# A change to a kernel

A Trainium2 kernel in raw Bass. Each change is traced through the code before it is run; then its result is given, and at the end why.

## The inputs

From the reference program:

~~~python
D_MODEL = 1024
BATCH = 1
SEQ = 256
DEPTH = 2
GRID_W = 64
CTX_LEN = 256
N_Q_HEADS = 8
N_KV_HEADS = 2
HEAD_DIM = 64
ATTN_WIDTH = N_Q_HEADS * HEAD_DIM
KV_WIDTH = N_KV_HEADS * HEAD_DIM
Q_BLOCK = 128
ROPE_THETA = 10000.0
POOL_WINDOWS = (2, 4, 8, 16)
N_POOL_GROUPS = 4
POOL_GROUP_DIM = 128
POOL_WIDTH = N_POOL_GROUPS * POOL_GROUP_DIM
MIX_IN_WIDTH = ATTN_WIDTH + 2 * KV_WIDTH + POOL_WIDTH
MIX_OUT_WIDTH = ATTN_WIDTH + POOL_WIDTH
CONV_WIDTH = D_MODEL
CONV_K = 3
N_EXPERTS = 16
EXPERT_FF = 1024
CAPACITY_FACTOR = 2
NORM_EPS = 1e-6
DEEPNORM_ALPHA = (2 * DEPTH) ** 0.25
DEEPNORM_BETA = (8 * DEPTH) ** -0.25
H_A = 8
NOPE = 64
ROPE_D = 32
V_A = 64
Q_LORA = 256
KV_LORA = 128
W_A = H_A * V_A
H_B = 8
HD_B = 64
W_B = H_B * HD_B
H_C = 8
HD_C = 64
W_C = H_C * HD_C
DECAY_LORA = 64
AAA_LORA = 64
MV_LORA = 32
SHIFT_COLS = 3 * W_C + DECAY_LORA + AAA_LORA
RWKV_DECAY_SCALE = 0.606531
GN_EPS = 64e-5
EPS = 1e-6
NEG_INF = -1e30
IN_COLS = sum(IN_SIZES)
def setup_inputs(seed=0):
    out = dict(first_inputs(seed))
    for name, value in second_inputs(seed + 1).items():
        if name != "x":
            out[name + "_2"] = value
    return out
def setup_inputs(seed=0):
    import zlib
    import numpy as np
    out = dict(_drawn_inputs(seed))
    spreads = {}
    factors = {'ctx': 8.0,
     'c_ctx': 3.175,
     'b_mod': 5.926,
     'q_norm_g': 8.0,
     'k_norm_g': 8.0,
     'pool_scale': 8.0,
     'mla_qa_g_2': 8.0,
     'mla_kva_g_2': 8.0,
     'mla_q_g_2': 8.0,
     'mla_knope_g_2': 8.0,
     'mla_krope_g_2': 8.0,
     'fox_q_g_2': 8.0,
     'fox_k_g_2': 8.0,
     'rwkv_k_k_2': 4.613,
     'rwkv_lnx_g_2': 6.202,
     'rwkv_lnx_b_2': 6.457}
    for name, (base, spread) in spreads.items():
        noise = np.random.default_rng([zlib.crc32(name.encode()), seed]).standard_normal(out[name].shape)
        drawn = base * np.exp(spread * noise) if base else spread * noise
        out[name] = __import__('jax').numpy.asarray(drawn.astype(out[name].dtype))
    for name, factor in factors.items():
        out[name] = (out[name] * factor).astype(out[name].dtype)
    return out
~~~

## The kernel

This version passes the check below. Parts that the changes do not touch are left out, as marked.

~~~python
from contextlib import ExitStack
import numpy as np
import concourse.bass as bass
from concourse import mybir
F32 = mybir.dt.float32
U32 = mybir.dt.uint32
ALU = mybir.AluOpType
ACT = mybir.ActivationFunctionType
AX_X = mybir.AxisListType.X
P = 128
T = 256
TT = T // P
D = 1024
KD = D // P
# ... lines 15 to 60 left out
def first_tables():
# ... lines 62 to 73 left out
    band = np.zeros((TT, P, 4, T))
# ... lines 75 to 150 left out
class Signal:
    def __init__(self, handle, marks):
        self.handle, self.marks, self.value, self.period = handle, marks, 0, 0
    def up(self, *key):
        self.value += 1
        self.marks[key] = self.value
        return self.handle, 1
# ... lines 158 to 161 left out
    def turn(self, g, *key):
        return self.handle, g * self.marks.get("period", 1) + self.marks.get(key, 1)
# ... lines 164 to 235 left out
def two_block_program(nc, w, out, marks, order):
# ... lines 237 to 251 left out
        before = latest.get(place[n])
# ... lines 253 to 262 left out
    with ExitStack() as ctx:
        def sb(name, cols, dt=F32):
            return ctx.enter_context(nc.sbuf_tensor(name, [P, cols], dt))
        ring = sb("ring", RING * SLOT)
        h_t = sb("h", TT * D)
        h = h_t[:, :].rearrange("p (a d) -> p a d", a=TT)
# ... lines 269 to 277 left out
        ps_t = ctx.enter_context(nc.psum_tensor("ps", [P, 8 * HALF], F32))
        def bank(b, n=HALF):
            return ps_t[:, b * HALF:b * HALF + n]
# ... lines 281 to 310 left out
        used = ctx.enter_context(nc.semaphore("weights_used"))
# ... lines 312 to 323 left out
        def consumed(key):
            return used, number[key] + 1
# ... lines 326 to 331 left out
        m0 = dict(mix=sc.take(2048, KD), pt=sc.take(1024, TT), q=sc.take(1024, 4), k=sc.take(512), v=sc.take(512, 4))
        m0["pooled"] = Scratch(sc.top).take(1024, 4)
        m0.update(prob=sc.take(1024, 2), prob_t=sc.take(1024, 2), stat=sc.take(64))
# ... lines 335 to 337 left out
        m0.update(ut=sc.take(2048, KD), uc=sc.take(2048, KD))
        m0.update(sq=sc.take(512), sd=sc.take(512), xn=sc.take(512), t1=sc.take(512), t2=sc.take(512))
# ... lines 340 to 344 left out
        ff = dict(xg=sc.take(1024, KD), hg=sc.take(1024), acc=sc.take(2048, TT), ht=sc.take(1024, KD), ye=sc.take(1024),
                  pick=sc.take(1024, TT), pick_g=sc.take(256, TT), put_g=sc.take(256), vals=sc.take(32), ex=sc.take(32, TT),
                  st=sc.take(16), idf=sc.take(32), cols=sc.take(8, 2), cols_g=sc.take(2, 2))
        pn = dict(t=ff["acc"], st=sc.take(24, TT), mv=sc.take(4, TT), rs=sc.take(4, TT))
        assert sc.top <= EXTRA, sc.top
        ff.update(wk=Scratch().take(256), di=Scratch(1024).take(512, E), dg=Scratch(1536).take(512, E), ut=Scratch(4096).take(2048, KD))
# ... lines 351 to 353 left out
        modcol_t = sb("modcol", 128)
        modcol = modcol_t[:, :].rearrange("p (l m k c) -> p l m k c", l=2, m=4, k=KD)
# ... lines 356 to 375 left out
        s2.update(rkv=sc.take(3072, 3, 4), wal=sc.take(256))
        raw0 = sc.top
        s2.update(raw=sc.take(2 * 4 * 257, 2, 4), diff=sc.take(1024, 4), vd=sc.take(256), nu=sc.take(1024, 4))
        v_first = gate_t[:, 0:1024].rearrange("p (j t) -> p j t", j=4)
        merged = ln_t[:, :].rearrange("p (k t) -> p k t", k=KD)
        xn_tok = arena[:, 4096:4096 + TT * D].rearrange("p (a d) -> p a d", a=TT)
# ... lines 382 to 387 left out
        rw.update(gb=sg.take(1024, 4, 2), gk=sg.take(1024, 4, 2))
        rw.update(eL=sc.take(512), kr=sc.take(1024, 2, 2, 2))
        b0 = sc.top
        rw.update(bt=sc.take(512, 2), kt=sc.take(512, 2), bh=sc.take(512, 2), kh=sc.take(512, 2), bonus=sc.take(512))
        rw.update(inv=sc.take(1024, 2, 2, 4))
        g0 = sc.top
        rw.update(prod=sc.take(512, 2, 4), lev0=sc.take(512, 4, 2), wk=sc.take(1024, 4, 2), v_tok=sc.take(512, 4, 2),
                  bh_tok=sc.take(512, 4, 2), kh_tok=sc.take(512, 4, 2), y=sc.take(512, 2), z=sc.take(512, 2),
                  odd=sc.take(256, 2, 2), even=sc.take(384, 3, 2), state=sc.take(256, 2, 2))
# ... lines 397 to 404 left out
        at2 = dict(oa=oa, ob=gate_t[:, D:2 * D].rearrange("p (j t) -> p j t", j=4), cq=sc.take(512, 2), ckv=sc.take(256),
                   q=sc.take(2048, 8), k=sc.take(2048, 8), v=sc.take(1024, TT), fq=sc.take(1024, 4), fk=sc.take(1024, 4),
                   fv=sc.take(1024, TT), sq=sc.take(1024, 2), sd=sc.take(1024, 2))
        ff_at = sc.top
        at2.update(xn=sc.take(512), t1=sc.take(512), t2=sc.take(512), score=sc.take(768, 2), prob=sc.take(768, 2),
                   prob_t=sc.take(768, 2), stat=sc.take(64), right=sc.take(256))
# ... lines 411 to 436 left out
        def weave_jobs(l):
            jobs = [(("in", l, n), i, at2[n][:, 2 * i:2 * i + 2]) for n in ("fq", "fk") for i in range(2)]
            jobs += [(("in", l, "fv"), a, at2["fv"][:, a]) for a in range(TT)]
# ... lines 440 to 487 left out
        def _(sp):
            n = 0
            while n < len(order):
                key, shape = order[n]
                if key[0] == "expert":
                    layer = key[1]
                    with sp.Fori(0, NG) as g:
                        for m in range(3 * KD):
                            i = n + m
                            sp.wait_ge(used, g * (3 * KD) + (i - WIDE + 1))
# ... lines 498 to 501 left out
                if occupant[n] is not None:
                    sp.wait_ge(used, occupant[n] + 1)
# ... lines 504 to 514 left out
            for a in range(TT):
                sp.wait_ge(*S("second_dve").at("residual", 1, a))
                sp.dma_start(out[0, a * P:(a + 1) * P], h[:, a]).then_inc(loaded("result")[0], 16)
            sp.wait_ge(*loaded("result", TT))
        @block.scalar
        def _(act):
# ... lines 521 to 529 left out
                act.wait_ge(*consumed(("mod", l, j)))
                if mod_before((l, j), 2):
                    act.wait_ge(*S("mod_pe").at("fold", *mod_before((l, j), 2)))
                A(parts[mod_half((l, j))], bank(mod_bank((l, j))), ACT.Copy).then_inc(*S("mod_act").up("part", l, j))
            def turned(name, dst, a, scale, bias):
                act.wait_ge(*S("turn_pe").at(name, a, 0))
                for k in range(4):
                    src = bank(4 + 2 * a)[:, k * P:(k + 1) * P]
                    if bias is None:
                        A(dst[:, k, a * P:(a + 1) * P], src, ACT.Copy, scale=scale(k)).then_inc(*S("turn_act").up(name, a, k))
                    else:
                        A(dst[:, k, a * P:(a + 1) * P], src, ACT.Identity, scale=scale(k), bias=bias(k)
                          ).then_inc(*S("turn_act").up(name, a, k))
            def norm(u, ready, x, rows, n, width, bufs, eps="eps"):
                Sn, Sp, Sv = S("norm_act"), S("norm_pe"), S("norm_dve")
                act.wait_ge(*ready)
                if u[-1] > 0:
                    act.wait_ge(*Sp.at("sum", u[:-1] + (u[-1] - 1,)))
                A(bufs["sq"][0:rows, 0:n], x, ACT.Square).then_inc(*Sn.up("sq", u))
                act.wait_ge(*Sp.at("sum", u))
                if u[-1] > 0:
                    act.wait_ge(*Sv.at("rs", u[:-1] + (u[-1] - 1,)))
                A(bufs["sd"][0:rows, 0:n], bank(2)[0:rows, 0:n], ACT.Sqrt, scale=1.0 / width,
                  bias=T1(eps)[0:rows]).then_inc(*Sn.up("sd", u))
            def attention0():
                Sa, Sp, Sv = S("att_act"), S("att_pe"), S("att_dve")
                st = m0["stat"]
                c = 0
                for w_ in range(10):
                    if w_ < 8:
                        for hh in range(2):
                            v = 2 * w_ + hh
                            act.wait_ge(*Sv.at("max", 0, w_))
                            if w_:
                                act.wait_ge(*Sp.at("turned", 0, v - 2))
                            A(m0["prob"][:, hh], bank(4 + hh), ACT.Exp, scale=0.125, bias=st[:, v:v + 1],
                              accum_out=st[:, 32 + v:33 + v]).then_inc(*Sa.up("exp", 0, v))
                    if w_ < len(MOD_STEPS):
                        for _ in range(MOD_STEPS[w_]):
                            mod_part(*MOD_GROUPS["attention"][c])
                            c += 1
                    if 1 <= w_ <= 8:
                        for hh in range(2):
                            v = 2 * (w_ - 1) + hh
                            act.wait_ge(*Sp.at("turned", 0, v))
                            if w_ >= 2:
                                act.wait_ge(*Sp.at("value", 0, w_ - 2))
                            A(m0["prob_t"][:, hh], bank((6, 3)[hh]), ACT.Copy).then_inc(*Sa.up("prob_t", 0, v))
            def post_norm(l, part, between):
                if (l, part) == (1, 1):
                    nc.scalar.preload_act_table_set(LN_EXP)
                for a in range(TT):
                    act.wait_ge(*S("post_dve").at("var", l, part, a))
                    if (l, part) == (1, 1):
                        A(pn["rs"][:, a, 0:1], pn["mv"][:, a, 1:2], ACT.Ln, bias=T1("eps")).then_inc(*S("post_act").up("log", l, part, a))
                        act.wait_ge(*S("post_act").at("log", l, part, a))
                        A(pn["rs"][:, a, 1:2], pn["rs"][:, a, 0:1], ACT.Exp, scale=-0.5).then_inc(*S("post_act").up("sd", l, part, a))
                    else:
                        A(pn["rs"][:, a, 0:1], pn["mv"][:, a, 1:2], ACT.Sqrt, bias=T1("eps")
                          ).then_inc(*S("post_act").up("sd", l, part, a))
                    between(a)
            def modulated(name, dst, l, m):
                return lambda a: turned(name, dst, a, lambda k: modcol[:, l, m + 1, k, 0:1], lambda k: modcol[:, l, m, k, 0:1])
            def ffn(l):
                Sa, Sp, Sv = S("ffn_act"), S("ffn_pe"), S("ffn_dve")
                act.wait_ge(*Sv.at("neg_max", l))
                for a in range(TT):
                    A(ff["ex"][:, a], bank(0)[:, a * E:(a + 1) * E], ACT.Exp, bias=ff["st"][:, 2 + a:3 + a],
                      accum_out=ff["st"][:, 4 + a:5 + a]).then_inc(*Sa.up("ex", l, a))
                Sx, Spx = S(f"expert{l}_act"), S(f"expert{l}_pe")
# ... lines 600 to 608 stand in the diff
                    for b in range(2):
                        act.wait_ge(*Spx.turn(g, "turned", b))
                        A(ff["ht"][:, 4 * b:4 * b + 4], bank(6 + b).rearrange("p (k n) -> p k n", k=4), ACT.Copy
                          ).then_inc(*Sx.up("ht", b))
                Sx.close_loop(NG)
            def layer_norm(l, a):
                Sa, st = S("second_act"), at2["stat"]
                if l and a == 0:
                    nc.scalar.preload_act_table_set(LN_EXP)
                act.wait_ge(*(S("second_dve").at("residual", l - 1, a) if l else S("post_dve").at("h", 1, 1, a)))
                A(xn_tok[:, a], h[:, a], ACT.Square, accum_out=st[:, 40 + a:41 + a]).then_inc(*Sa.up("square", l, a))
                act.wait_ge(*Sa.at("square", l, a))
                A(st[:, 42 + a:43 + a], st[:, 40 + a:41 + a], ACT.Ln, scale=1.0 / D, bias=T1("eps")).then_inc(*Sa.up("log_ms", l, a))
                act.wait_ge(*Sa.at("log_ms", l, a))
                A(st[:, 44 + a:45 + a], st[:, 42 + a:43 + a], ACT.Exp, scale=-0.5).then_inc(*Sa.up("root", l, a))
            def layer_turn(l, a):
                turned(f"sec{l}", s2["ht"], a, lambda k: PC(f"norm_g{l}", k), None)
            def second(l):
                Sa, Sp, Sv = S("second_act"), S("second_pe"), S("second_dve")
                if l:
                    for a in range(TT):
                        layer_norm(l, a)
                        layer_turn(l, a)
                else:
                    layer_turn(l, 1)
                for n in range(4):
                    act.wait_ge(*consumed(("in", l, "rkv", n) if n < 3 else ("in", l, "lora")))
                    act.wait_ge(*Sv.at("edge", l, n % 2))
                    if n >= 2:
                        act.wait_ge(*Sv.at("mixed", l, n - 2))
                    if n < 3:
                        src = ps_t[:, 2 * n * HALF:(2 * n + 2) * HALF].rearrange("p (j t) -> p j t", j=4)
                        A(s2["raw"][:, n % 2, :, 1:257], src, ACT.Copy).then_inc(*Sa.up("raw", l, n))
                    else:
                        A(s2["raw"][:, 1, 0, 1:257], bank(6, T), ACT.Copy).then_inc(*Sa.up("raw", l, n))
                nc.scalar.preload_act_table_set("sigmoid_and_others")
                act.wait_ge(*Sv.at("mixed", l, 3))
                A(s2["wal"][0:64], s2["wal"][0:64], ACT.Tanh).then_inc(*Sa.up("tanh", l))
                if l:
                    act.wait_ge(*Sp.at("v_down"))
                    A(s2["vd"][0:32], bank(2, T)[0:32], ACT.Copy).then_inc(*Sa.up("v_down"))
                    for j in range(4):
                        act.wait_ge(*Sp.at("v_up"))
                        A(s2["nu"][:, j], bank(4 + j // 2)[:, j % 2 * T:j % 2 * T + T], ACT.Sigmoid, bias=PC("v0", j)
                          ).then_inc(*Sa.up("nu", j))
                for p in range(2):
                    recurrence(l, p)
                attention_parts(l)
            def recurrence(l, p):
                Sa, Sp, Sv, So = S("rwkv_act"), S("rwkv_pe"), S("rwkv_dve"), S("rwkv_pool")
                K = (l, p)
                jobs = fill_jobs(l)
                def filled(point):
                    for n in range(filled_by(p, point - 1) if point else filled_by(p - 1, len(FILL_POINTS) - 1) if p else 0,
                                   filled_by(p, point)):
                        key, i, dst = jobs[n]
                        act.wait_ge(*(consumed(key) if i else S("fill_pe").at(l, n)))
                        src = bank(fill_bank(n)).rearrange("p (j t) -> p j t", j=2)
                        if key[2] == "merge":
                            A(dst, src, ACT.Tanh, scale=0.5).then_inc(*S("fill_act").up(l, n))
                        else:
                            A(dst, src, ACT.Silu).then_inc(*S("fill_act").up(l, n))
                if p:
                    nc.scalar.preload_act_table_set("sigmoid_and_others")
                act.wait_ge(*Sp.at("lora", *K))
                if p or l:
                    act.wait_ge(*Sv.at("o", *((l, p - 1) if p else (l - 1, 1))))
                if p == 0:
                    act.wait_ge(*(S("second_dve").at("blend", 1) if l else S("second_dve").at("mixed", 0, 3)))
                for jj in range(2):
# ... lines 679 to 688 left out
                A(rw["tmp"], rw["tmp"], ACT.Exp, scale=-0.5).then_inc(*Sa.up("kk_rs", *K))
                act.wait_ge(*Sv.at("exponents", *K))
                A(rw["eN"], rw["L"], ACT.Exp, scale=-1.0).then_inc(*Sa.up("eN", *K))
# ... lines 692 to 726 left out
                A(rw["tmp2"], bank(5), ACT.Ln, scale=1.0 / 64, bias=T1("gn_eps")).then_inc(*Sa.up("gn_log", *K))
                act.wait_ge(*Sa.at("gn_log", *K))
                A(rw["tmp2"], rw["tmp2"], ACT.Exp, scale=-0.5).then_inc(*Sa.up("gn_rs", *K))
                filled(16)
            def attention_parts(l):
# ... lines 732 to 739 left out
                def root(s):
# ... lines 741 to 747 left out
                    A(sd, bank(2 + s % 2, m)[r0:r1], ACT.Ln, scale=1.0 / width, bias=T1("eps")[r0:r1]).then_inc(*S("norm_act").up("log", u))
                    act.wait_ge(*S("norm_act").at("log", u))
                    A(sd, sd, ACT.Exp, scale=-0.5).then_inc(*S("norm_act").up("sd", u))
                def forget_gate():
# ... lines 752 to 755 left out
                    A(f, f, ACT.Exp, scale=-1.0).then_inc(*Sa.up("exp", l))
# ... lines 757 to 769 left out
            def woven(l, step):
                for n in range(woven_by(step - 1) if step > 0 else 0, woven_by(step) if step >= 0 else 0):
                    key, i, dst = weave_jobs(l)[n]
                    act.wait_ge(*(consumed(key) if i else S("weave_pe").at(l, n)))
                    if key[2] == "merge":
                        A(dst, bank(fill_bank(n)).rearrange("p (j t) -> p j t", j=2), ACT.Tanh, scale=0.5
# ... lines 776 to 780 left out
            def attention2(l):
# ... lines 782 to 784 left out
                for u in range(17):
                    if u < 16:
# ... lines 787 to 789 left out
                        for a in range(TT):
# ... lines 791 to 807 left out
            for i, (n, x) in enumerate((("x_t", "ut"), ("ctx_t", "uc"))):
                act.wait_ge(*loaded(n))
                for k in range(0, KD, 2):
                    A(m0[x][:, k], m0[x][:, k], ACT.Identity, scale=modcol[:, 0, 1, k, i:i + 1], bias=modcol[:, 0, 0, k, i:i + 1]
# ... lines 812 to 838 left out
        def _(pe):
            M = nc.tensor.matmul
            def mod_fold(l, j):
# ... lines 842 to 856 left out
                if summed:
                    mm.then_inc(used, 1)
                else:
                    mm.then_inc(*S("mod_pe").up("fold", l, j))
            def mod_chunk(l, j, fold=True):
# ... lines 862 to 873 left out
                mm.then_inc(used, 1)
# ... lines 875 to 880 left out
            def turn(name, src, a, ready):
                pe.wait_ge(*ready(a))
                for k in range(KD):
                    mm = nc.tensor.transpose(bank(4 + 2 * a + k // 4)[:, k % 4 * P:k % 4 * P + P], src[:, a, k * P:(k + 1) * P],
                                             T1("ident"))
                    if k % 4 == 3:
                        mm.then_inc(*S("turn_pe").up(name, a, k // 4))
# ... lines 888 to 911 left out
            def mixer0():
# ... lines 913 to 923 left out
                mm.then_inc(used, 1)
# ... lines 925 to 945 left out
                mm.then_inc(used, 1)
# ... lines 947 to 950 left out
                for a in range(TT):
# ... lines 952 to 956 left out
                mm.then_inc(used, 1)
# ... lines 958 to 1008 left out
            def pool0():
                Sp = S("pool_pe")
                band = T2("band").rearrange("p (a g t) -> p a g t", a=TT, g=4)
# ... lines 1012 to 1018 left out
                for g in range(4):
                    if g >= 2:
                        pe.wait_ge(*S("pool_act").at("mean", g - 2))
                    for a in range(TT):
# ... lines 1023 to 1028 left out
            def mix_out(l, mix, *ready):
# ... lines 1030 to 1033 left out
                for a in range(TT):
                    for j in range(2):
                        key = ("mix_out", l, j)
                        mm = project(bank(2 * a + j), lambda k: mix[:, k, a * P:(a + 1) * P], lambda k: slot(key)[:, k])
                        if a:
                            mm.then_inc(used, 1)
                        else:
                            mm.then_inc(*S("mix_pe").up("out", l, j))
            def mixer1():
# ... lines 1043 to 1045 left out
                first = ("conv_in", 2)
                turn("mix1", h, 0, ready)
                turned("mix1", 0)
                pe.wait_ge(*has_landed(first))
                by_halves(0, slot(first), ut, 0)
                turn("mix1", h, 1, ready)
                turned("mix1", 1)
                by_halves(0, slot(first), ut, 1).then_inc(used, 1)
                mod_fold(*early[0])
                for n, j in enumerate((2, 4, 3, 5, 0, 1)):
                    if n == 0:
                        continue
                    key = ("conv_in", j)
                    pe.wait_ge(*has_landed(key))
                    if n == 2:
                        pe.wait_ge(*S("conv_act").at("c", 3))
                    if n == 3:
                        pe.wait_ge(*S("conv_dve").at("z", 3))
                    if n == 4:
                        pe.wait_ge(*S("conv_act").at("c", 7))
                    if n == 5:
                        pe.wait_ge(*S("conv_dve").at("z", 7))
                    b0 = (0, 2, 0, 2, 0, 2)[n]
                    for i in range(4):
                        mm = project(bank(b0 + i // 2)[:, i % 2 * T:i % 2 * T + T],
                                     lambda k: slot(key)[:, k, i * P:(i + 1) * P], lambda k: ut[:, k])
                    mm.then_inc(used, 1)
                    if n == 2:
                        pe.wait_ge(*S("mod_dve").at("gate", *early[-1]))
                    group, first, end = MOD_BEHIND[n]
                    for c in MOD_GROUPS[group][first:end]:
                        mod_fold(*c)
            def ffn(l):
                Sa, Sp, Sv = S("ffn_act"), S("ffn_pe"), S("ffn_dve")
                pe.wait_ge(*loaded("router", l + 1))
                router = small_t[:, 512:640].rearrange("p (k e) -> p k e", k=KD)
                for a in range(TT):
                    turn(f"ffn{l}", h, a, lambda a: S("post_dve").at("h", l, 0, a))
                    turned(f"ffn{l}", a)
                    if a == 0:
                        pe.wait_ge(*S("post_dve").at("weighed", l, 0, 0, 1))
                    mm = project(bank(0)[:, a * E:(a + 1) * E], lambda k: ff["ut"][:, k, a * P:(a + 1) * P], lambda k: router[:, k])
                mm.then_inc(*Sp.up("logits", l))
                pe.wait_ge(*Sv.at("share", l, 1))
                for a in range(TT):
                    mm = nc.tensor.transpose(bank(1)[0:E, a * P:(a + 1) * P], ff["ex"][:, a], T1("ident"))
                mm.then_inc(*Sp.up("shares", l))
                pe.wait_ge(*Sv.at("spread", l))
                M(bank(0), T1("ones")[0:E], ff["di"][0:E], start=True, stop=True).then_inc(*Sp.up("rows", l))
                for g in range(NG):
                    M(ps_t[:, HALF + g:HALF + g + 1], ff["di"][0:E, g * EG:(g + 1) * EG], T1("ones")[0:E, 0:1],
                      start=True, stop=True)
                pe.wait_ge(*Sv.at("spread_gates", l))
                for g in range(NG):
                    mm = M(ps_t[:, HALF + 4 + g:HALF + 5 + g], ff["dg"][0:E, g * EG:(g + 1) * EG], T1("ones")[0:E, 0:1],
                           start=True, stop=True)
                mm.then_inc(*Sp.up("cols", l))
                Sx, Sax, Svx, Spl = (S(f"expert{l}_{e}") for e in ("pe", "act", "dve", "pool"))
                base = number[("expert", l, 0)]
                def streamed(g, m, k):
                    i = base + m * KD + k
                    pe.wait_ge(landed[place[i]], g * (16 * 3 * KD // WIDE) + arrived[i])
                    return room(i, EG * D).rearrange("p (e f) -> p e f", e=EG)
                def products(b, x, k, wk):
                    for half in range(2):
                        for e in range(EG):
                            mm = M(bank(b + half)[32 * e:32 * e + 32], x[:, k, 32 * e:32 * e + 32],
                                   wk[:, e, half * HALF:(half + 1) * HALF], start=k == 0, stop=k == KD - 1,
                                   tile_position=(0, 32 * e))
                    return mm
# ... lines 1116 to 1133 stand in the diff
                            k = 4 * b + i
                            mm = nc.tensor.transpose(bank(6 + b)[:, i * P:(i + 1) * P], ff["hg"][:, k * P:(k + 1) * P],
                                                     T1("ident"))
                        mm.then_inc(*Sx.up("turned", b))
                    for k in range(KD):
                        if k % 4 == 0:
                            pe.wait_ge(*Sax.turn(g, "ht", k // 4))
                        mm = products(4, ff["ht"], k, streamed(g, 2, k))
                        mm.then_inc(used, 1)
                    for a in range(TT):
                        for half in range(2):
                            if a == 0:
                                pe.wait_ge(*Svx.turn(g, "ye", half))
                            M(bank(2 * a + half), ff["put_g"][:, a * P:(a + 1) * P], ff["ye"][:, half * HALF:(half + 1) * HALF],
                              start=True, stop=True).then_inc(*Sx.up("y", a, half))
                Sx.close_loop(NG)
            def second(l):
                Sa, Sp, Sv = S("second_act"), S("second_pe"), S("second_dve")
                ht = s2["ht"]
                first = ("in", l, "rkv", 0)
                for a in range(TT):
                    turn(f"sec{l}", xn_tok, a, lambda a: Sv.at("normed", l, a))
                    turned(f"sec{l}", a)
                    if a == 0:
                        pe.wait_ge(*has_landed(first))
                    mm = by_halves(0, slot(first), ht, a)
                mm.then_inc(used, 1)
                def tiles(key, banks, lhs0=0, n=4):
                    for i in range(n):
                        mm = project(bank(banks[i // 2])[:, i % 2 * T:i % 2 * T + T],
                                     lambda k: slot(key)[:, k, lhs0 + i * P:lhs0 + (i + 1) * P], lambda k: ht[:, k])
                    return mm
                for n in range(1, 3):
                    key = ("in", l, "rkv", n)
                    pe.wait_ge(*has_landed(key))
                    tiles(key, (2 * n, 2 * n + 1)).then_inc(used, 1)
                key = ("in", l, "lora")
                pe.wait_ge(*has_landed(key))
                tiles(key, (6,), n=1).then_inc(used, 1)
                pe.wait_ge(*loaded("small2", 3 * l + 3))
                lora = small_t[:, 0:512]
                if l:
                    pe.wait_ge(*Sv.at("mixed", 1, 2))
                    pe.wait_ge(*Sa.at("raw", 1, 2))
                    vdw = small_t[:, 512:640].rearrange("p (k n) -> p k n", k=4)
                    project(bank(2, T)[0:32], lambda k: vdw[:, k], lambda k: s2["rkv"][:, 2, k], 4).then_inc(*Sp.up("v_down"))
                    pe.wait_ge(*Sa.at("v_down"))
                    for j in range(4):
                        mm = M(bank(4 + j // 2)[:, j % 2 * T:j % 2 * T + T], small_t[0:32, 640 + j * P:640 + (j + 1) * P],
                               s2["vd"][0:32], start=True, stop=True)
                    mm.then_inc(*Sp.up("v_up"))
                filler = fill_tiles(l)
                for p in range(2):
                    recurrence(l, p, lora, ht, filler)
                attention_parts(l)
            def fill_tiles(l):
                for n, (key, i, _) in enumerate(fill_jobs(l)):
                    if i == 0:
                        pe.wait_ge(*has_landed(key))
                    if n >= 2:
                        pe.wait_ge(*S("fill_act").at(l, n - 2))
                    for x in range(2):
                        for k in range(KD):
                            c = (2 * i + x) * P
                            mm = M(bank(fill_bank(n))[:, x * T:x * T + T], slot(key)[:, k, c:c + P], s2["ht"][:, k],
                                   start=k == 0, stop=k == KD - 1)
                            if x and k == KD - 1:
                                if i:
                                    mm.then_inc(used, 1)
                                else:
                                    mm.then_inc(*S("fill_pe").up(l, n))
                            yield
            def weave_tiles(l):
                for n, (key, i, _) in enumerate(weave_jobs(l)):
# ... lines 1208 to 1210 left out
                    for x in range(2):
                        for k in range(KD):
# ... lines 1213 to 1220 left out
                            if k == KD - 1 and x == (0 if key[2] == "fv" else 1):
                                if i:
                                    mm.then_inc(used, 1)
# ... lines 1224 to 1226 left out
            def recurrence(l, p, lora, ht, filler):
# ... lines 1228 to 1359 left out
                def latent(i):
# ... lines 1361 to 1371 left out
                    else:
                        project(bank(1)[64:FF + 2 * H2, T:2 * T], lambda k: slot(key)[:, k, K_R:G_A], lambda k: ht[:, k]).then_inc(used, 1)
# ... lines 1374 to 1406 left out
            def attention_parts(l):
# ... lines 1408 to 1413 left out
                def produce(s):
# ... lines 1415 to 1424 left out
                    if s == 9:
                        mm.then_inc(used, 1)
# ... lines 1427 to 1449 left out
                for s in range(UNITS):
# ... lines 1451 to 1455 left out
                    if s in (11, 13):
# ... lines 1457 to 1459 left out
                        if a:
                            mm.then_inc(used, 1)
# ... lines 1462 to 1468 left out
                for x, b in enumerate(BRANCHES):
# ... lines 1470 to 1479 left out
                    mm.then_inc(used, 1)
# ... lines 1481 to 1483 left out
                for a in range(TT):
                    for j in range(2):
# ... lines 1486 to 1492 left out
                        if a:
                            mm.then_inc(used, 1)
                        else:
                            mm.then_inc(*Sp.up("out", l, j))
            def attention2(l, weaver):
                Sa, Sp, Sv = S("att_act"), S("att_pe"), S("att_dve")
                for u in range(18):
                    if u < 16:
# ... lines 1501 to 1510 left out
                        for a in range(TT):
# ... lines 1512 to 1559 left out
        def _(ve):
# ... lines 1561 to 1575 left out
            def mod_sum(l, j):
# ... lines 1577 to 1581 left out
                for k in range(KD):
                    scale = md["condT"][:, k, 0:1]
                    if k:
                        ve.wait_ge(*S("mod_dve").at("sum", l, j, k - 1))
                        V.scalar_tensor_tensor(out=part, in0=slot(key)[:, k], scalar=scale, in1=part, op0=ALU.mult, op1=ALU.add
                                               ).then_inc(*S("mod_dve").up("sum", l, j, k))
                    else:
                        V.tensor_scalar(part, slot(key)[:, k], scale, None, ALU.mult).then_inc(*S("mod_dve").up("sum", l, j, k))
            def mod_columns(l, group, *which):
# ... lines 1591 to 1593 left out
                for m in which:
                    o = par_at[f"b_mod{l}{(0, 1, 3, 4)[m]}"][0]
                    folded = bank(MOD_COLUMNS[group], 64).rearrange("p (m k c) -> p m k c", m=4, k=KD)
                    V.scalar_tensor_tensor(out=modcol[:, l, m], in0=folded[:, m], scalar=float(m % 2),
                                           in1=par[:, o:o + KD].unsqueeze(2).to_broadcast([P, KD, 2]),
                                           op0=ALU.add, op1=ALU.add).then_inc(*Sv.up("columns", l, m))
            def turned(name, dst, a, scale, bias):
                ve.wait_ge(*S("turn_pe").at(name, a, 1))
                for k in range(4, KD):
                    src = bank(5 + 2 * a)[:, k % 4 * P:k % 4 * P + P]
                    if bias is None:
                        V.tensor_scalar(dst[:, k, a * P:(a + 1) * P], src, scale(k), None, ALU.mult).then_inc(*S("turn_dve").up(name, a, k))
                    else:
                        V.tensor_scalar(dst[:, k, a * P:(a + 1) * P], src, scale(k), bias(k), ALU.mult, ALU.add
                                        ).then_inc(*S("turn_dve").up(name, a, k))
            def modulated(name, dst, l, m):
                return lambda a: turned(name, dst, a, lambda k: modcol[:, l, m + 1, k, 0:1], lambda k: modcol[:, l, m, k, 0:1])
# ... lines 1611 to 1639 left out
            def mixer0():
# ... lines 1641 to 1652 left out
                for a in range(TT):
# ... lines 1654 to 1694 left out
            def post_norm(l, part, ready, between):
# ... lines 1696 to 1699 left out
                for a in range(TT):
# ... lines 1701 to 1739 left out
                late = MOD_GROUPS["late"]
                for j in range(8):
                    if j == 4:
                        for c in late[1:4]:
                            mod_sum(*c)
                    ve.wait_ge(*consumed(("conv_in", 4 + j // 4)))
                    ve.wait_ge(*S("conv_act").at("c", j))
                    V.tensor_tensor(m1["z"][:, j, 1:257], bank(2 + j % 4 // 2)[:, j % 2 * T:j % 2 * T + T], m1["c"][:, j],
                                    ALU.mult).then_inc(*Sv.up("z", j))
                for c in late[4:]:
                    mod_sum(*c)
                ve.wait_ge(*Sv.at("z", 7))
                for i in range(3):
                    for j in range(8):
                        if i == 0:
                            V.tensor_scalar(m1["conv"][:, j], m1["z"][:, j, 0:T], PC("conv_w", j), None, ALU.mult
                                            ).then_inc(*Sv.up("tap", i, j))
                        else:
                            ve.wait_ge(*Sv.at("tap", i - 1, j))
                            V.scalar_tensor_tensor(out=m1["conv"][:, j], in0=m1["z"][:, j, i:i + T], scalar=PC("conv_w", i * KD + j),
                                                   in1=m1["conv"][:, j], op0=ALU.mult, op1=ALU.add).then_inc(*Sv.up("tap", i, j))
                for j in range(8):
                    if j == 4:
                        for c in late[0:2]:
                            mod_gate(*c)
                        mod_columns(1, "late", 2, 3)
                    ve.wait_ge(*consumed(("conv_in", j // 4)))
                    ve.wait_ge(*Sv.at("tap", 2, j))
                    V.tensor_tensor(m1["mix"][:, j], bank(j // 2)[:, j % 2 * T:j % 2 * T + T], m1["conv"][:, j], ALU.mult
                                    ).then_inc(*Sv.up("mix", j))
            def ffn(l):
                Sa, Sp, Sv = S("ffn_act"), S("ffn_pe"), S("ffn_dve")
                wk, vals, st = ff["wk"][0:E], ff["vals"][0:E], ff["st"]
                ve.wait_ge(*Sp.at("logits", l))
                V.tensor_reduce(st[:, 0:2], bank(0, 2 * E).rearrange("p (a e) -> p a e", a=TT), AX_X, ALU.max
                                ).then_inc(*Sv.up("row_max", l))
                ve.wait_ge(*Sv.at("row_max", l))
                V.tensor_scalar(st[:, 2:4], st[:, 0:2], -1.0, None, ALU.mult).then_inc(*Sv.up("neg_max", l))
                ve.wait_ge(*Sa.at("ex", l, 1))
                V.reciprocal(st[:, 6:8], st[:, 4:6]).then_inc(*Sv.up("inverse", l))
                ve.wait_ge(*Sv.at("inverse", l))
                for a in range(TT):
                    V.tensor_scalar(ff["ex"][:, a], ff["ex"][:, a], st[:, 6 + a:7 + a], None, ALU.mult
                                    ).then_inc(*Sv.up("share", l, a))
                ve.wait_ge(*Sp.at("shares", l))
                V.tensor_copy(wk, bank(1, T)[0:E]).then_inc(*Sv.up("wk", l, 0))
                for r in range(4):
                    ve.wait_ge(*Sv.at("wk", l, r))
                    m8 = vals[:, 8 * r:8 * r + 8]
                    V.max(m8, wk).then_inc(*Sv.up("max8", l, r))
                    ve.wait_ge(*Sv.at("max8", l, r))
                    V.max_index(idx_u[0:E, 8 * r:8 * r + 8], m8, wk).then_inc(*Sv.up("index", l, r))
                    if r < 3:
                        ve.wait_ge(*Sv.at("index", l, r))
                        V.match_replace(wk, m8, wk, -1.0).then_inc(*Sv.up("wk", l, r + 1))
                ve.wait_ge(*Sv.at("index", l, 3))
                V.tensor_copy(ff["idf"][0:E], idx_u[0:E, :]).then_inc(*Sv.up("values", l))
                ve.wait_ge(*Sv.at("values", l))
                own = T2("own_expert")[0:E].rearrange("p (e s) -> p e s", e=E)
                V.tensor_tensor(ff["di"][0:E], own, ff["idf"][0:E].unsqueeze(1).to_broadcast([E, E, CAP]), ALU.mult
                                ).then_inc(*Sv.up("spread", l))
                V.tensor_tensor(ff["dg"][0:E], own, vals.unsqueeze(1).to_broadcast([E, E, CAP]), ALU.mult
                                ).then_inc(*Sv.up("spread_gates", l))
                ve.wait_ge(*Sp.at("rows", l))
                for a in range(TT):
                    V.tensor_scalar(ff["pick"][:, a], bank(0), T2("token")[:, a:a + 1], None, ALU.is_equal
                                    ).then_inc(*Sv.up("pick", l, a))
                ve.wait_ge(*Sp.at("cols", l))
                V.tensor_copy(ff["cols"], bank(1, 8).rearrange("p (c g) -> p c g", c=2)).then_inc(*Sv.up("cols", l))
                Sx, Sax, Spx, Spl = (S(f"expert{l}_{e}") for e in ("dve", "act", "pe", "pool"))
                base = number[("expert", l, 0)]
# ... lines 1811 to 1819 stand in the diff
                                    ).then_inc(*up("put"))
                    ve.wait_ge(used, g * (3 * KD) + (base + 2 * KD))
                    ve.wait_ge(*Sax.turn(g, "silu"))
                    for b in range(2):
                        V.tensor_tensor(ff["hg"][:, b * HALF:(b + 1) * HALF], bank(2 + b), ff["hg"][:, b * HALF:(b + 1) * HALF],
                                        ALU.mult).then_inc(*up("hidden", b))
                    ve.wait_ge(used, g * (3 * KD) + (base + 3 * KD))
                    for b in range(2):
                        V.tensor_tensor(ff["ye"][:, b * HALF:(b + 1) * HALF], bank(4 + b), gate[:, 1, b * HALF:(b + 1) * HALF], ALU.mult
                                        ).then_inc(*up("ye", b))
                    if g == NG - 1:
                        continue
                    for a in range(TT):
                        ve.wait_ge(*Spx.turn(g, "y", a, 1))
                        y = ps_t[:, 2 * a * HALF:(2 * a + 2) * HALF]
                        if g:
                            V.tensor_tensor(ff["acc"][:, a], y, ff["acc"][:, a], ALU.add).then_inc(*up("acc", a))
                        else:
                            V.scalar_tensor_tensor(out=ff["acc"][:, a], in0=h[:, a], scalar=ALPHA, in1=y, op0=ALU.mult, op1=ALU.add
                                                   ).then_inc(*up("acc", a))
                Sx.close_loop(NG)
            def layer_scale(l, a):
                ve.wait_ge(*S("second_act").at("root", l, a))
                V.tensor_scalar(xn_tok[:, a], h[:, a], at2["stat"][:, 44 + a:45 + a], None, ALU.mult
                                ).then_inc(*S("second_dve").up("normed", l, a))
            def layer_turn(l, a):
                turned(f"sec{l}", s2["ht"], a, lambda k: PC(f"norm_g{l}", k), None)
            def second(l):
                Sa, Sp, Sv = S("second_act"), S("second_pe"), S("second_dve")
                if l == 0:
                    layer_scale(l, 1)
                for i in range(2):
                    V.memset(s2["raw"][:, i, :, 0:1], 0.0).then_inc(*Sv.up("edge", l, i))
                layer_turn(l, 1)
                ve.wait_ge(*Sv.at("edge", l, 1))
                for n in range(4):
                    ve.wait_ge(*Sa.at("raw", l, n))
                    if n:
                        ve.wait_ge(*Sv.at("mixed", l, n - 1))
                    tiles = 4 if n < 3 else 1
                    raw, diff = s2["raw"][:, n % 2, 0:tiles], s2["diff"][:, 0:tiles]
                    V.tensor_tensor(diff, raw[:, :, 0:T], raw[:, :, 1:T + 1], ALU.subtract).then_inc(*Sv.up("diff", l, n))
                    ve.wait_ge(*Sv.at("diff", l, n))
                    for j in range(tiles):
                        dst = s2["rkv"][:, n, j] if n < 3 else s2["wal"]
                        ins = V.scalar_tensor_tensor(out=dst, in0=diff[:, j], scalar=PC(f"mu{l}", 4 * n + j), in1=raw[:, j, 1:T + 1],
                                                     op0=ALU.mult, op1=ALU.add)
                        ins.then_inc(*Sv.up(*(("mixed", l, n) if j == tiles - 1 else ("mixing", l, n, j))))
                if l == 0:
                    ve.wait_ge(*Sv.at("mixed", l, 2))
                    V.tensor_copy(v_first, s2["rkv"][:, 2]).then_inc(*Sv.up("v_first"))
                else:
                    ve.wait_ge(*Sv.at("mixed", l, 3))
                    V.tensor_tensor(s2["diff"], v_first, s2["rkv"][:, 2], ALU.subtract).then_inc(*Sv.up("towards"))
                    ve.wait_ge(*Sv.at("towards"))
                    ve.wait_ge(*Sa.at("nu", 3))
                    V.tensor_tensor(s2["diff"], s2["diff"], s2["nu"], ALU.mult).then_inc(*Sv.up("by_nu"))
                    ve.wait_ge(*Sv.at("by_nu"))
                    V.tensor_tensor(s2["rkv"][:, 2], s2["rkv"][:, 2], s2["diff"], ALU.add).then_inc(*Sv.up("blend", 1))
                    ve.wait_ge(*Sv.at("blend", 1))
                for p in range(2):
                    recurrence(l, p)
                attention_parts(l)
            def recurrence(l, p):
                Sa, Sp, Sv, So = S("rwkv_act"), S("rwkv_pe"), S("rwkv_dve"), S("rwkv_pool")
                K = (l, p)
                r, k, v = (s2["rkv"][:, i, 2 * p:2 * p + 2].rearrange("p j t -> p (j t)") for i in range(3))
                half = lambda ap, jj: ap[:, jj * T:jj * T + T]
                flat = lambda ap: ap.rearrange("p j t -> p (j t)")
                def mul(dst, a, b, *key):
                    V.tensor_tensor(dst, a, b, ALU.mult).then_inc(*Sv.up(*key))
# ... lines 1891 to 2003 left out
            def attention_parts(l):
# ... lines 2005 to 2084 left out
                for a in range(TT):
# ... lines 2086 to 2143 left out
            for i, (n, x) in enumerate((("x_t", "ut"), ("ctx_t", "uc"))):
                ve.wait_ge(*loaded(n))
                for k in range(1, KD, 2):
                    V.tensor_scalar(m0[x][:, k], m0[x][:, k], modcol[:, 0, 1, k, i:i + 1], modcol[:, 0, 0, k, i:i + 1],
# ... lines 2148 to 2152 left out
            summed = lambda l: lambda a, half: S(f"expert{l}_pe").turn(NG - 1, "y", a, half)
# ... lines 2154 to 2171 left out
        def _(po):
# ... lines 2173 to 2188 left out
            def ffn(l):
                Sx = S(f"expert{l}_pool")
                base = number[("expert", l, 0)]
                po.wait_ge(*S("ffn_dve").at("pick", l, 1))
                Sx.open_loop()
                with po.Fori(0, NG) as g:
                    po.wait_ge(used, g * (3 * KD) + (base - KD))
                    G.tensor_copy(ff["pick_g"], ff["pick"][:, :, bass.ds(g * P, P)]).then_inc(*Sx.up("pick"))
                    po.wait_ge(*S("ffn_dve").at("cols", l))
                    po.wait_ge(used, g * (3 * KD) + (base + 1))
                    G.tensor_copy(ff["cols_g"], ff["cols"][:, :, bass.ds(g, 1)]).then_inc(*Sx.up("cols"))
                Sx.close_loop(NG)
            def second(l):
                Sv, So = S("second_dve"), S("second_pool")
                if l == 0:
                    po.wait_ge(*S("expert1_dve").turn(NG - 1, "put"))
# ... lines 2205 to 2283 left out
~~~

## The check

Each version is built for the chip and then run in the instruction-level simulator with its race detector on. The run must end, and the outputs must be finite and agree with the reference within bounds. A version can fail by a data race, a semaphore race, a deadlock, NaN or inf, wrong values, a read of memory that it has not written, or a refusal by the build. The simulator fills memory that was never written with NaN and refuses most reads of bytes that still belong to an earlier tile. The race detector takes semaphore waits and drains, with what follows from them, as order. Queue order serves between TensorE's matmuls and transposes, except in the row-tile case below; on another engine it does not order a compute instruction's write after an earlier compute instruction's read, whatever the distance. It also counts as data races, when nothing orders them, two engines on one PSUM bank and 32-partition quadrant, reads included; two matmuls from different row tiles of one tiling mode into one bank and quadrant; and two Pool instructions in which different Q7 cores both read or both write the same 16 partitions, the cores being counted from each operand's start partition. A wait on an engine's compute instruction covers its earlier compute instructions. Most reads of SBUF or PSUM bytes last written under another tensor's name are refused, padding included.

## Change 1, to the kernel above

~~~diff
--- before.py
+++ after.py
@@ -600,9 +600,9 @@
                 base = number[("expert", l, 0)]
                 Sx.open_loop()
                 with act.Fori(0, NG) as g:
-                    act.wait_ge(*Spx.turn(g, "gather", 0))
-                    for k in range(KD // 2):
-                        A(ff["xg"][:, k], bank(6)[:, k * P:(k + 1) * P], ACT.Identity, scale=modcol[:, l, 3, k, 0:1],
+                    for k in range(1, KD, 2):
+                        act.wait_ge(*Spx.turn(g, "gather", k))
+                        A(ff["xg"][:, k], bank(6)[:, k // 2 * P:k // 2 * P + P], ACT.Identity, scale=modcol[:, l, 3, k, 0:1],
                           bias=modcol[:, l, 2, k, 0:1]).then_inc(*Sx.up("xg", k))
                     act.wait_ge(used, g * (3 * KD) + (base + KD))
                     A(ff["hg"], ps_t[:, 0:2 * HALF], ACT.Silu).then_inc(*Sx.up("silu"))
@@ -1116,18 +1116,20 @@
                 Sx.open_loop()
                 with pe.Fori(0, NG) as g:
                     pe.wait_ge(*Spl.turn(g, "pick"))
+                    def gather(k):
+                        for a in range(TT):
+                            mm = M(bank(7 - k % 2)[:, k // 2 * P:k // 2 * P + P], h[:, a, k * P:(k + 1) * P], ff["pick_g"][:, a],
+                                   start=a == 0, stop=a == 1)
+                        mm.then_inc(*Sx.up("gather", k))
+                    gather(0)
+                    gather(1)
                     for k in range(KD):
-                        for a in range(TT):
-                            mm = M(bank(6 + k // 4)[:, k % 4 * P:k % 4 * P + P], h[:, a, k * P:(k + 1) * P], ff["pick_g"][:, a],
-                                   start=a == 0, stop=a == 1)
-                        if k % 4 == 3:
-                            mm.then_inc(*Sx.up("gather", k // 4))
-                    pe.wait_ge(*Sax.turn(g, "xg", 3))
-                    pe.wait_ge(*Svx.turn(g, "xg", 7))
-                    for m in range(2):
-                        for k in range(KD):
-                            mm = products(2 * m, ff["xg"], k, streamed(g, m, k))
-                            mm.then_inc(used, 1)
+                        pe.wait_ge(*(Sax if k % 2 else Svx).turn(g, "xg", k))
+                        products(0, ff["xg"], k, streamed(g, 0, k)).then_inc(used, 1)
+                        if k + 2 < KD:
+                            gather(k + 2)
+                    for k in range(KD):
+                        products(2, ff["xg"], k, streamed(g, 1, k)).then_inc(used, 1)
                     for b in range(2):
                         pe.wait_ge(*Svx.turn(g, "hidden", b))
                         for i in range(4):
@@ -1811,9 +1813,9 @@
                 Sx.open_loop()
                 for g in range(NG):
                     up = Sx.again if g else Sx.up
-                    ve.wait_ge(*Spx.turn(g, "gather", 1))
-                    for k in range(KD // 2, KD):
-                        V.tensor_scalar(ff["xg"][:, k], bank(7)[:, k % 4 * P:k % 4 * P + P], modcol[:, l, 3, k, 0:1],
+                    for k in range(0, KD, 2):
+                        ve.wait_ge(*Spx.turn(g, "gather", k))
+                        V.tensor_scalar(ff["xg"][:, k], bank(7)[:, k // 2 * P:k // 2 * P + P], modcol[:, l, 3, k, 0:1],
                                         modcol[:, l, 2, k, 0:1], ALU.mult, ALU.add).then_inc(*up("xg", k))
                     ve.wait_ge(*Spl.turn(g, "cols"))
                     V.tensor_scalar(ff["put_g"], T2("iota"), ff["cols_g"][:, 0], ff["cols_g"][:, 1], ALU.is_equal, ALU.mult
~~~

### Trace

1. Diff in order.
   - Scalar hunk: the odd slices xg[1,3,5,7] are now written on this engine. They come from bank 6, columns `k // 2 * P`, each behind its own wait `("gather", k)`. The increments stay at four `("xg", k)` plus silu and two ht.
   - Tensor hunk: a helper `gather(k)` writes bank `7 - k % 2`, columns `k // 2 * P`, and raises `("gather", k)`, eight per trip instead of two. Gathers 0 and 1 go first. Then each product k of m=0 (banks 0, 1) waits for xg k and is followed by gather k+2. The m=1 products (banks 2, 3) follow in a loop of their own.
   - Vector hunk: the even slices xg[0,2,4,6] from bank 7, columns `k // 2 * P`, each behind `("gather", k)`.

2. Do producer and consumer agree on addresses? k=0 gives bank 7, columns 0:128; the Vector read for k=0 is `bank(7)[:, 0:128]`. k=1 gives bank 6, 0:128; the Scalar read matches. k=4: bank 7, 256:384. k=7: bank 6, 384:512, which ends exactly at the bank's 512 fp32. The modcol columns are indexed by the true k on both sides, and xg is written at slot k, so all eight slices are covered once: odd by Scalar, even by Vector. Values are unchanged.

3. Can the Tensor engine write bank 6 or 7 while its reader is in it?
   - Trip start: gather(0) writes 7, gather(1) writes 6. Vector may read 7 during gather(1), which is another bank.
   - k=0: the wait is `Svx ... "xg", 0`, so Vector's read of bank 7 is finished before gather(2) writes bank 7.
   - k=1: the wait is `Sax ... "xg", 1`, before gather(3) into bank 6.
   - k=5: xg 5 is waited for, then gather(7) goes into bank 6. k=6 and k=7 wait for xg 6 and xg 7 and issue no gather.
   - So each bank has one gather outstanding, and its reader is waited for before the next. This matters because the Trainium skill's PSUM page says two engines in one bank and quadrant collide even at disjoint columns; the alternating banks with the waits keep that from happening.

4. Bank 6/7 reuse within and across trips. The transposes of hg write banks 6 and 7 after the waits for xg 7 and xg 6 made in the k loop. Scalar reads them for ht 0 and ht 1; the m=2 products wait for `("ht", 0)` at k=0 and `("ht", 1)` at k=4. The next trip's gather(0) and gather(1) follow in the same queue, so Scalar's reads are over. Before trip 0 the opening wait on the pick is unchanged, and both banks were written there before too; the body of the Tensor engine's `turned` is left out, but its call precedes the logits as before.

5. Accumulation bits. The m=0 products now stay open in banks 0 and 1 across k=0..7 with gathers in between. Does a gather's `start=a == 0` clear their bits? The PSUM page of the Trainium skill makes the cleared region the one 2 KiB bank of the output times the quadrants written, so banks 6 or 7 only. A gather's own two matmuls are adjacent, so nothing clears between a=0 and a=1. gather(2) clears bits over gather(0)'s finished data, but data remain and no later matmul adds there. Row tiles: the products carry `tile_position=(0, 32 * e)`, row 0 for all, over distinct quadrants; a gather uses all rows and shares no bank with them.

6. The old waits for `xg 3` and `xg 7` are gone from ahead of the first product. What did they guard besides xg? In trip g-1 Vector's acc reads banks 0..3 (`y = ps_t[:, 2 * a * HALF:...]`), and trip g's product k=0 overwrites banks 0 and 1. Vector's xg 0 of trip g comes after acc of trip g-1 in its program, and the product waits for that xg 0; a wait on an engine's compute instruction covers its earlier compute instructions. Scalar's silu read of banks 0, 1 in trip g-1 precedes `hidden` via `Sax.turn(g, "silu")`, and y follows ye. These are therefore ordered still, with the earlier increment sufficing.

7. Does xg get overwritten while a product reads it? Scalar's write of xg[1] in trip g waits for gather 1 of trip g, which lies after every product of trip g-1 in Tensor order, and matmuls complete in program order. Vector's xg[0] likewise behind gather 0. Within a trip each slice is written once, before product k, and the m=1 loop reads slices whose eight waits have all been made.

8. The pool's thresholds.
   - pick_g for trip g waits `used >= g*24 + base - 8`, i.e. sixteen products of trip g-1 done; gather(7) is issued after product 5, so all gathers are over.
   - cols_g for trip g waits `g*24 + base + 1`, now met by product k=0, which waited only for xg 0 rather than xg 7. The earlier reader is Vector's put of trip g-1, ahead of xg 0 of trip g in Vector's order. Covered.
   - put_g, written by Vector in trip g, is read by y of trip g-1: Vector has waited for gather 0 of trip g, behind those y matmuls.

9. Semaphore counts. The Tensor period goes from 2+2+4=8 to 8+2+4=14; `turn` takes period and marks from the recorded pass, so `g * 14 + mark` follows. Trip 1's gather 0 has mark 1 plus 14 when the semaphore starts at zero. Vector still raises four xg, put, two hidden, two ye, two acc; Scalar still seven. `summed` uses the same period. The `used` increments remain eight for m=0, eight for m=1, eight for m=2, so silu's `base + KD`, Vector's `base + 2 * KD` and the loader's waits keep their meaning. The bodies of `again` and `close_loop` are left out; the number and order of increments per trip on Vector fit the old pattern.

10. Is there a wait cycle? Product k needs xg k, xg k needs gather k, and gather k is issued before product k-1 or earlier (k=2 after product 0; k=7 after product 5). Vector's wait for pool cols comes after all four of its xg, and pool cols needs only product 0, which needs xg 0. The last trip is the same, with acc skipped after ye. The chain moves forward throughout.

11. Operands: Identity with per-partition scale and bias from PSUM to SBUF on Scalar, and mult/add with pointer scalars on Vector, are the same instruction forms with other slices. `gather` keeps `mm` local, each returned matmul gets one increment, and no new buffer appears. Before trip 0 the arena bytes under xg are reached through the same pick wait and Tensor order, whichever of the two engines writes a slice.

12. Weighing: no fault found. The riskiest new access is gather(k+2) entering a bank its reader has just used, closed by `pe.wait_ge(*(Sax if k % 2 else Svx).turn(g, "xg", k))`. Second is the first product over banks 0 and 1 after acc, closed by that line at k=0. The remaining doubt lies in unseen lines and the number of register-valued waits. The forecast is a pass.

Verdict before the run: it passes the check (chance of passing: 90 in 100).

### Result

The version passed the check. It also gave the right result on a Trainium2 chip.

## Why change 1 passed

A near version failed with a data race:

~~~text
PsumBankConflict: PSUM bank conflict (core 0): PE WRITE(ps) and the earlier DVE READ(ps) both use PSUM bank 1, partitions 0-31, and nothing orders them: the earlier instruction is DVE instruction #150 and engine PE is only synchronized with DVE instructions through #149.
Prior Instruction I-7881 : DVE TensorCopy wait:S[ffn_pe]>=4 out=[dt.float32@arena_set+7792:[[24832, 128], [1, 8]]] in=[dt.float32@ps_set+512:[[4096, 128], [1, 8]]]  update:S[ffn_dve]++1
[cut]
~~~

From that version to this one:

~~~diff
--- before.py
+++ after.py
@@ -601,5 +601,5 @@
                 Sx.open_loop()
                 with act.Fori(0, NG) as g:
-                    for k in range(0, KD, 2):
+                    for k in range(1, KD, 2):
                         act.wait_ge(*Spx.turn(g, "gather", k))
                         A(ff["xg"][:, k], bank(6)[:, k // 2 * P:k // 2 * P + P], ACT.Identity, scale=modcol[:, l, 3, k, 0:1],
@@ -1119,5 +1119,5 @@
                     def gather(k):
                         for a in range(TT):
-                            mm = M(bank(6 + k % 2)[:, k // 2 * P:k // 2 * P + P], h[:, a, k * P:(k + 1) * P], ff["pick_g"][:, a],
+                            mm = M(bank(7 - k % 2)[:, k // 2 * P:k // 2 * P + P], h[:, a, k * P:(k + 1) * P], ff["pick_g"][:, a],
                                    start=a == 0, stop=a == 1)
                         mm.then_inc(*Sx.up("gather", k))
@@ -1125,5 +1125,5 @@
                     gather(1)
                     for k in range(KD):
-                        pe.wait_ge(*(Svx if k % 2 else Sax).turn(g, "xg", k))
+                        pe.wait_ge(*(Sax if k % 2 else Svx).turn(g, "xg", k))
                         products(0, ff["xg"], k, streamed(g, 0, k)).then_inc(used, 1)
                         if k + 2 < KD:
@@ -1814,5 +1814,5 @@
                 for g in range(NG):
                     up = Sx.again if g else Sx.up
-                    for k in range(1, KD, 2):
+                    for k in range(0, KD, 2):
                         ve.wait_ge(*Spx.turn(g, "gather", k))
                         V.tensor_scalar(ff["xg"][:, k], bank(7)[:, k // 2 * P:k // 2 * P + P], modcol[:, l, 3, k, 0:1],
~~~

The weakest place is the first trip, where product 0 writes banks 0 and 1. Just before the loop the Vector engine runs `V.tensor_copy(ff["cols"], bank(1, 8)...)`. The Tensor engine's trip opens only on the Pool's pick, and that rests on `S("ffn_dve").at("pick", l, 1)`, which comes before this copy.

Here `pe.wait_ge(*(Sax if k % 2 else Svx).turn(g, "xg", k))` makes product 0 wait for the Vector engine's own xg 0, issued after the copy. By the check's rule, a wait on a compute instruction covers that engine's earlier compute instructions.

In the near version, `(Svx if k % 2 else Sax)` made product 0 wait on Scalar's xg 0, while Vector began at xg 1. The message shows the gap: DVE #150, a TensorCopy of 8 columns from `ps_set+512`, is unordered, and PE is synchronized only through #149, likely the second pick. The PE instruction is not named; bank 1, partitions 0-31 is likely product 0 with `half` 1, `e` 0.

In the kernel before the change, `pe.wait_ge(*Svx.turn(g, "xg", 7))` gave the cover. The same wait also covers the `acc` reads of banks 0 to 3 in later trips; whether those would race in the near version is not run.

The trace in hindsight. The forecast was right. Step 6 decided it: it asked what the removed waits guarded besides xg and closed banks 0 and 1 with Vector's xg 0. It named only readers of trip g-1, Vector's `acc` and Scalar's silu. It missed the first trip's reader, the `cols` copy from bank 1, which is the pair the near version hit; the closing line is the same. Step 4 examined only banks 6 and 7 before trip 0.

Step 10 is false in "pool cols needs only product 0": the Pool also waits for `S("ffn_dve").at("cols", l)`, which Vector raises before its loop, so no cycle follows.

The recounted 14, 7 and 16 hold. The pass settles step 12's doubt over unseen lines and register-valued waits for this version.

To carry over. When a change splits one wait before a PSUM-writing loop into several, check for the first write of the first trip which engine last read those banks before the loop, and that the remaining wait is on a compute instruction of that engine issued after the read, or that the read is covered by what otherwise follows from the waits and drains.
